# A change to a kernel

A Trainium2 kernel in raw Bass. Each change is traced through the code before it is run; then its result is given, and at the end why.

## The inputs

From the reference program:

~~~python
D_MODEL = 1024
BATCH = 1
SEQ = 512
DEPTH = 2
PLE_DIM = 256
HEAD_DIM = 64
SB_WIDTH = D_MODEL // 4
SB_HEADS = SB_WIDTH // HEAD_DIM
MLA_WIDTH = D_MODEL // 2
MLA_HEADS = MLA_WIDTH // HEAD_DIM
MLA_NOPE_DIM = 64
MLA_ROPE_DIM = 32
MLA_V_DIM = HEAD_DIM
MLA_Q_RANK = 384
MLA_KV_RANK = 256
CONV_WIDTH = D_MODEL // 4
CONV_K = 3
MIX_WIDTH = SB_WIDTH + MLA_WIDTH + CONV_WIDTH
IN_SIZES = (SB_WIDTH, SB_WIDTH, SB_WIDTH,
            MLA_Q_RANK, MLA_KV_RANK, MLA_ROPE_DIM,
            CONV_WIDTH, CONV_WIDTH, CONV_WIDTH)
IN_WIDTH = sum(IN_SIZES)
D_FF = 2816
Q_BLOCK = 128
ROPE_BASE = 10000.0
EPS = 1e-6
NEG_INF = -1e30
N_HEADS_A = 12
N_KV_A = 4
IDX_HEADS = 8
IDX_DIM = 64
IDX_ROPE_DIM = 32
TOPK_MAX = 256
DIL_PATTERNS = ((128, 1), (512, 4), (2048, 16))
HEADS_PER_DIL = 4
N_MEM_HEADS = 4
MEM_TOKENS = 256
D_FF_2 = ((8 * D_MODEL // 3 + 255) // 256) * 256
BLK = 128
ROPE_THETA = 10000.0
NEG = -1e30
A_IN = sum(A_SIZES)
B_IN = sum(B_SIZES)
def setup_inputs(seed=0):
    out = dict(first_inputs(seed))
    for name, value in second_inputs(seed + 1).items():
        if name != "x":
            out[name + "_2"] = value
    return out
def setup_inputs(seed=0):
    import zlib
    import numpy as np
    out = dict(_drawn_inputs(seed))
    spreads = {}
    factors = {'g_mla_q': 6.565,
     'g_mla_kv': 4.512,
     'g_ple_pre': 3.488,
     'l0_norm_mix_2': 7.922,
     'l0_norm_mem_2': 8.0,
     'l0_norm_ffn_2': 7.766,
     'l1_norm_mix_2': 8.0,
     'l1_norm_mem_2': 22.373,
     'l1_norm_ffn_2': 21.551}
    for name, (base, spread) in spreads.items():
        noise = np.random.default_rng([zlib.crc32(name.encode()), seed]).standard_normal(out[name].shape)
        drawn = base * np.exp(spread * noise) if base else spread * noise
        out[name] = __import__('jax').numpy.asarray(drawn.astype(out[name].dtype))
    for name, factor in factors.items():
        out[name] = (out[name] * factor).astype(out[name].dtype)
    return out
~~~

## The kernel

This version passes the check below. Parts that the changes do not touch are left out, as marked.

~~~python
from contextlib import ExitStack, contextmanager
import numpy as np
import concourse.bass as bass
from concourse import mybir
P = 128
D, S, DEPTH = 1024, 512, 2
KD = D // P
QB = S // P
PLE = 256
HD = 64
FF = 2816
KF = FF // P
QR, KVR = 384, 256
KQ, KKV = QR // P, KVR // P
MH, NOPE, ROPE = 8, 64, 32
MQ = NOPE + ROPE
SBH = 4
MEM = 256
# ... lines 19 to 23 left out
NEG = -1e30
TAKEN = -3e38
# ... lines 26 to 36 left out
NV = V_CONV + 6
W_FFN0, W_MIX1, W_FFN1, W_FINAL, W_MEM0, W_MEM1, W_FIRST = range(0, 56, 8)
W_INV = 56
# ... lines 40 to 48 stand in the diff
TWO_PI = 2.0 * np.pi
PI_A = float(np.float32(6.28125))
PI_B = float(int((TWO_PI - PI_A) * 2 ** 20) / 2 ** 20)
PI_C = float(TWO_PI - PI_A - PI_B)
ROUND = 12582912.0
class Counts:
# ... lines 55 to 59 left out
        for i, per in self.loops:
# ... lines 61 to 63 left out
    def full(self, s, k=1):
        self.items[s.name] = self.items.get(s.name, 0) + k
        return self._value(s) + self.credit.get(s.name, 0)
    def room(self, s, k=1):
        self.items[s.name] = self.items.get(s.name, 0) + k
        return self._value(s)
    def now(self, s):
        return self._value(s) + self.credit.get(s.name, 0)
# ... lines 72 to 74 left out
        key = (str(self.e.engine), self.calls)
# ... lines 76 to 81 left out
        per = {s: v - before.get(s, 0) for s, v in self.items.items()}
# ... lines 83 to 85 left out
def program(nc, A, trips):
    ctx = ExitStack()
    at = [-(-nc.sbuf_base // 32) * 32]
# ... lines 89 to 93 left out
    def sb(name, shape, dt=F32, offset=None):
        n = int(np.prod(shape[1:])) * (2 if dt == BF16 else 4)
        o = region(-(-n // 32) * 32) if offset is None else offset
        return nc.alloc_sbuf_tensor_at(name, list(shape), dt, offset=o)
    KB = 1024
    X = sb("X", [P, KD, S])
    HHo, HLo = region(16 * KB), region(16 * KB)
    HH = sb("HH", [P, KD, S], F32R, offset=HHo)
    HL = sb("HL", [P, KD, S], F32R, offset=HLo)
# ... lines 103 to 106 left out
    SQo = region(4 * KB)
    SQ = sb("SQ", [P, 2, S], offset=SQo)
    To = region(4 * KB)
    T = sb("T", [P, 2, S], offset=To)
    MRAW = sb("MRAW", [P, NM], offset=To)
    Yo = region(16 * KB)
    Y = sb("Y", [P, KD, S], offset=Yo)
    GS, US = Y[:, 0:2], Y[:, 2:4]
    cf = sb("cf", [P, NC_F])
    mb = sb("mb", [P, NM], BF16)
    identb = sb("identb", [P, P], BF16)
# ... lines 118 to 125 stand in the diff
    ar = region(88 * KB)
    slot_at += [ar + 72 * KB, ar + 80 * KB]
    raw = [sb(f"raw{j}", [P, TILES * P], offset=o) for j, o in enumerate(slot_at)]
    WL = [sb(f"WL{j}", [P, TILES * P], F32R, offset=o) for j, o in enumerate(slot_at)]
    WH = [sb(f"WH{j}", [P, TILES * P], F32R, offset=o + 4 * KB) for j, o in enumerate(slot_at)]
    HIDH = sb("HIDH", [P, KF, S], F32R, offset=ar)
    HIDL = sb("HIDL", [P, KF, S], F32R, offset=ar + KF * 2 * KB)
    PROJ = sb("PROJ", [P, 20, S], offset=ar)
    QM = sb("QM", [P, MH, S], offset=ar + 40 * KB)
    tabF = sb("tabF", [P, 2, S], offset=ar + 40 * KB)
    tabI = sb("tabI", [P, 2, S], offset=ar + 44 * KB)
# ... lines 137 to 140 left out
    NH = sb("NH", [P, KD, MEM], F32R, offset=ar + 56 * KB)
    NL = sb("NL", [P, KD, MEM], F32R, offset=ar + 64 * KB)
    KVM = sb("KVM", [P, 4, MEM], offset=ar + 72 * KB)
# ... lines 144 to 151 stand in the diff
        OH["mem_" + kind], OL["mem_" + kind] = OH[kind], OL[kind]
    PH = sb("PH", [P, 2, S], F32R, offset=HHo + 12 * KB)
    PL = sb("PL", [P, 2, S], F32R, offset=HLo + 12 * KB)
# ... lines 155 to 160 stand in the diff
    SBL = sb("SBL", [P, 10 * P], offset=Yo + 6 * KB)
    SBW = sb("SBW", [P, 10 * P], offset=Yo + 11 * KB)
    POSI = sb("POSI", [P, S], I32, offset=HLo)
# ... lines 164 to 167 left out
    PA, PB, PC, PD = (ctx.enter_context(nc.psum_tensor(f"ps{x}", [P, 2, S], F32)) for x in "ABCD")
    MS_Y, MS_X = PD[:, 0], PD[:, 1]
    credit = {}
    def sem(name, start=0):
        credit[name] = start
        return ctx.enter_context(nc.semaphore(name))
# ... lines 174 to 194 left out
    pj_done = sem("pj_done", 2)
    vt_ready, vt_done = sem("vt_ready"), sem("vt_done", 2)
    z_ready, zl_ready, zsp_ready, e_ready, w_ready = map(sem, ("z_ready", "zl_ready", "zsp_ready", "e_ready", "w_ready"))
    sbo_ready = sem("sbo_ready")
    cv_ready = sem("cv_ready")
    oh_ready, ol_ready = sem("oh_ready"), sem("ol_ready")
# ... lines 201 to 203 left out
    rot_ready, rot_done = sem("rot_ready"), sem("rot_done", 2)
    s_ready, nm_ready, p_exp, p_norm, pt_ready, pv_done = map(sem, ("s_ready", "nm_ready", "p_exp", "p_norm", "pt_ready", "pv_done"))
    pt_done = sem("pt_done", 2)
    key_shared = sem("key_shared")
# ... lines 208 to 213 stand in the diff
    pos_in, tab_saved = sem("pos_in"), sem("tab_saved")
    tab_arg, tab_ok = sem("tab_arg"), sem("tab_ok")
    out_done = sem("out_done")
    saved = {k: nc.dram_tensor(f"table_{k}", (P, 2, S), F32, kind="Internal").ap() for k in "FI"}
    ident, tri, onen = cf[:, C_ID:C_ID + P], cf[:, C_TRI:C_TRI + P], cf[:, C_ONEN:C_ONEN + P]
# ... lines 219 to 221 left out
    C_CONV, C_SQ, C_SK, C_SV, C_CQ, C_KR = 0, 8, 10, 12, 14, 19
    def mla_rows():
        for c in range(MH // 2):
            for b in range(QB):
                for h in (2 * c, 2 * c + 1):
                    n = (b + 1) * P
                    q = QM[0:MQ, h, b * P:(b + 1) * P]
                    yield h, q, [(PROJ[0:MQ, h, 0:n], mb[:, M_CAUSAL:M_CAUSAL + P], b * P, 0, n)], \
                        [VTM[:, j, h * HD:(h + 1) * HD] for j in range(b + 1)], slice(b * P, (b + 1) * P)
    def dsa_rows():
        for c in range(6):
            for b in range(QB):
                for half in range(2):
                    r = slice(64 * half, 64 * half + 64)
                    kv = 2 * (c // 3) + half
                    n = (b + 1) * P
# ... lines 238 to 255 stand in the diff
                for h in (2 * c, 2 * c + 1):
                    r = slice(64 * (h % 2), 64 * (h % 2) + 64)
                    yield h, PROJ[r, first_q + h // 2, b * P:(b + 1) * P], \
                        [(KVM[r, h // 2, :], None, 0, 0, MEM)], \
                        [values[:, j, h * HD:(h + 1) * HD] for j in range(MB)], slice(b * P, (b + 1) * P)
    CHUNKS = {"dsa": [10, 11, 12, 13, 14, 15] + list(range(10)) + [16, 17], "dil": list(range(IN_DIL))}
    QUERIES = {"dsa": [0, 1, 2, 3, 4, 5, 16, 17], "dil": [0, 1, 6, 7, 12, 13, 18, 19]}
# ... lines 263 to 287 stand in the diff
    def row_width(row):
        return max(seg[-2] + seg[-1] for seg in row[2])
    def groups(blocks):
        return [(g, min(4, blocks - g)) for g in range(0, blocks, 4)]
    def pairs_of(which):
        rows = RAN[which]()
# ... lines 294 to 302 left out
    def v_list(which):
        if which == "sb":
            return [([PROJ[:, C_SV + c, b * P:(b + 1) * P] for b in range(QB)], VT[:, 0, :, c * P:(c + 1) * P]) for c in range(2)]
        if which == "mla":
            return [([PROJ[:, C_SV + c, b * P:(b + 1) * P] for b in range(QB)], VTM[:, :, c * P:(c + 1) * P]) for c in range(4)]
        if which == "dsa":
            return [([PROJ[:, 8 + c, b * P:(b + 1) * P] for b in range(QB)], VT[:, 0, :, c * P:(c + 1) * P]) for c in range(2)]
        if which in ("mem_dsa", "mem_dil"):
            return [([KVM[:, 2 + c, b * P:(b + 1) * P] for b in range(MB)], VMEM[which[4:]][:, :, c * P:(c + 1) * P]) for c in range(2)]
        out = [([PROJ[:, 4 + c, b * P:(b + 1) * P] for b in range(QB)], VT[:, 0, :, c * P:(c + 1) * P]) for c in range(2)]
        for g in (1, 2):
            out += [([PROJ[:, 6 * g + 4 + c, b::QB] for b in range(QB)], VT[:, g, :, c * P:(c + 1) * P]) for c in range(2)]
        return out
# ... lines 316 to 324 left out
    block = ctx.enter_context(nc.Block())
# ... lines 326 to 329 left out
        def load(j, lag):
            v = n.room(piece_used)
            sp.wait_ge(piece_used, v + (AHEAD - lag))
            sp.dma_start(raw[j][:], A["w"][bass.ds(v - 1, 1)].rearrange("a p n -> p (a n)")).then_inc(landed[j], 16)
# ... lines 334 to 379 left out
        def ring(pieces, tiles=TILES):
# ... lines 381 to 384 left out
        def rounds(pieces, tiles=TILES):
# ... lines 386 to 423 left out
    def _(pe):
# ... lines 425 to 431 left out
        def piece(slot, out, hi, lo, tiles, start=True, stop=True, cols=(0, P), first_tile=0, done=piece_used):
# ... lines 433 to 552 left out
        def project_mix():
# ... lines 554 to 558 left out
            with n.loop((IN_A - 6) // 4):
                for p in range(4):
                    pe.wait_ge(pj_done, n.room(pj_done))
                    whole(PA[:, p % 2])
        def project_gates():
            first_pair((PC[:, 0], PC[:, 1]))
            mean_square_x()
            pe.wait_ge(em_done, n.now(em_done))
            for g in range(2, KD):
                if g >= 4:
                    pe.wait_ge(pj_done, n.now(pj_done) + g - 1)
                whole(PA[:, g % 2], RING + g - 2 if g < 4 else None)
            n.room(pj_done, KD)
        def to_tokens(which):
# ... lines 573 to 584 stand in the diff
        def stick_breaking_and_latent_heads():
            def z(u):
                h, b = SB_UNITS[u]
# ... lines 588 to 591 left out
                pe.matmul(sb_bank(b)[:, 0:P], identb[:], mb[:, M_STRICT:M_STRICT + P], start=False, stop=True).then_inc(z_ready, 1)
            def r(u):
                h, b = SB_UNITS[u]
                pe.wait_ge(zsp_ready, n.full(zsp_ready))
                for k in range(b, QB):
                    o = sb_bank(b)[:, (k - b) * P:]
                    mm = pe.matmul(o, tri if k == b else onen, SBL[:, sb_at(k):sb_at(k) + sb_w(k)], start=False,
                                   stop=k == QB - 1, skip_group_check=True)
                mm.then_inc(e_ready, 1)
            def pv(h):
                pe.wait_ge(w_ready, w_base + QB * (h + 1))
                for b in range(QB):
                    o = PD[64 * (h % 2):64 * (h % 2) + 64, h // 2, b * P:S]
                    mm = pe.matmul(o, VT[:, 0, b, h * HD:(h + 1) * HD], SBW[:, sb_at(b):sb_at(b) + sb_w(b)],
# ... lines 606 to 630 left out
        def turn(which):
            pe.wait_ge(vt_done, n.now(vt_done))
            pe.wait_ge(pt_done, n.now(pt_done))
            rotate(rope_list(which))
        def rotate(ropes):
# ... lines 636 to 641 stand in the diff
            pe.wait_ge(rot_done, n.now(rot_done))
            pe.wait_ge(vt_done, n.now(vt_done))
            pe.wait_ge(ol_ready, n.now(ol_ready))
# ... lines 645 to 651 stand in the diff
                    for x, (h, q, segs, values, cols) in enumerate(pairs[j]):
                        qa, key, mask, at_mask, at_key, w = (q, *segs[s]) if q is not None else segs[s]
                        mm = pe.matmul(score_bank(which, 2 * j + x)[:, at_key:at_key + w], qa, key, start=at_key % S == 0,
                                       stop=mask is None, skip_group_check=True)
                for x, (h, q, segs, values, cols) in enumerate(pairs[j]):
                    for seg in segs:
                        mask, at_mask = seg[-4], seg[-3]
                        if mask is not None:
                            mm = pe.matmul(score_bank(which, 2 * j + x)[:, at_mask:at_mask + mask.shape[-1]], identb[:], mask,
                                           start=False, stop=True, skip_group_check=True)
                mm.then_inc(s_ready, 1)
            def turn_pair(j):
                nonlocal turns
                pe.wait_ge(p_norm, n.full(p_norm, 2))
                blocks = [probs(which, 2 * j + x)[:, b * P:(b + 1) * P] for x in range(2) for b in range(len(pairs[j][x][3]))]
                for g, m in groups(len(blocks)):
                    pe.wait_ge(pt_done, n.room(pt_done))
                    for b in range(m):
                        t = pe.transpose(PC[:, turns % 2, b * P:(b + 1) * P], blocks[g + b], ident)
                    t.then_inc(pt_ready, 1)
                    turns += 1
            def weigh(j):
                nonlocal weighed
                if j % 4 == 0 and j >= 8:
                    pe.wait_ge(ol_ready, out_base + j // 4 - 1)
                weighed += len(groups(pair_blocks(pairs[j])))
                pe.wait_ge(pt_done, turned_base + weighed)
                blocks = len(pairs[j][0][3])
                for b in range(blocks):
                    for x, (h, q, segs, values, cols) in enumerate(pairs[j]):
                        o = PD[64 * x:64 * x + 64, (h // 2) % 2, cols]
                        mm = pe.matmul(o, values[b], turned(which, j, x * blocks + b), start=b == 0, stop=b == blocks - 1,
                                       skip_group_check=True)
                mm.then_inc(pv_done, 1)
# ... lines 686 to 695 stand in the diff
            pe.wait_ge(ol_ready, n.now(ol_ready))
            pe.wait_ge(pt_done, n.now(pt_done))
            with n.loop(KD // 4):
# ... lines 699 to 706 left out
        def next_piece(p, between=None):
            pe.wait_ge(pj_done, n.room(pj_done))
# ... lines 709 to 714 left out
        def project_dsa():
            base = n.now(lr_ready)
# ... lines 717 to 792 left out
        for kind in ("dsa", "dil"):
            if kind == "dsa":
# ... lines 795 to 799 left out
                attend("mem_dsa")
                pe.wait_ge(sel_ready, n.full(sel_ready, QB))
                attend("dsa")
# ... lines 803 to 812 stand in the diff
                pe.wait_ge(ol_ready, n.now(ol_ready))
                pe.wait_ge(pt_done, n.now(pt_done))
                for m in range(KD):
# ... lines 816 to 819 left out
                    piece(held, PC[:, m % 2], OH["dil"], OL["dil"], 4, first_tile=4 * (m % 2), done=piece_used if m % 2 else part_done)
# ... lines 821 to 823 left out
    def _(act):
        n = Counts(act, credit, trips)
        def load(dst, src, s):
            act.dma_start(dst, src).then_inc(s, 16)
# ... lines 828 to 840 left out
        def rstd(src, out, size, ready, extra=0.0, w=S):
# ... lines 842 to 869 left out
        def squares(chunks, bank, size, out, extra=0.0, w=S):
# ... lines 871 to 906 left out
        def outputs(pieces, tabs=()):
            if tabs:
                tables_for(ACT.Sin)
            for m in range(KD):
# ... lines 911 to 913 left out
                act.activation(SQ[:, m % 2], PC[:, m % 2], ACT.Square).then_inc(ysq_ready, 1)
                act.activation(Y[:, m], PC[:, m % 2], ACT.Copy).then_inc(out_free, 1)
                if m < 2 * len(tabs):
                    tab = tabs[m // 2][:, m % 2]
                    act.wait_ge(tab_arg, n.full(tab_arg))
                    act.activation(tab, tab, ACT.Sin).then_inc(tab_ok, 1)
                    n.full(tab_ok)
# ... lines 921 to 930 stand in the diff
                e = SBE[:, u % 3, 0:sb_w(b)]
                act.wait_ge(z_ready, n.full(z_ready))
                if u >= 3:
# ... lines 934 to 936 left out
                act.activation(e, e, ACT.Exp, scale=-1.0).then_inc(act_step, 1)
                act.wait_ge(act_step, n.full(act_step))
                act.activation(e, e, ACT.Ln, bias=1.0).then_inc(zl_ready, 1)
            def weight(u):
# ... lines 941 to 944 left out
                act.activation(SBW[:, sb_at(b):sb_at(b) + sb_w(b)], sb_bank(b), ACT.Exp).then_inc(w_ready, 1)
# ... lines 946 to 953 left out
            for c in range(2):
                act.activation(HH[:, c], PD[:, c], ACT.Copy).then_inc(oh_ready, 1)
        def attend(which):
            pairs = pairs_of(which)
# ... lines 958 to 966 stand in the diff
                nonlocal turns
                slots = turned_slots(which)
# ... lines 969 to 979 stand in the diff
                    copy_turned(j - late)
                if j - late > 0 and (j - late) % 4 == 0:
                    c = (j - late - 1) // 4
                    act.wait_ge(pv_done, used_base + j - late)
                    act.activation(OH[which][:, O_AT[which] + c], PD[:, c % 2], ACT.Copy).then_inc(oh_ready, 1)
            n.full(pv_done, len(pairs))
# ... lines 986 to 988 left out
        with n.loop(DEPTH) as layer:
# ... lines 990 to 1012 left out
            for m in range(KD):
                act.wait_ge(pj_done, n.full(pj_done))
# ... lines 1015 to 1021 left out
            residual(lambda k: v_col(V_NEXT + k))
        for kind in ("dsa", "dil"):
            pieces = IN_DSA if kind == "dsa" else IN_DIL
            n.full(piece_used, pieces + 4)
# ... lines 1026 to 1032 stand in the diff
                act.activation(NH[:, k], NRAW[:, k], ACT.Copy, scale=w_col((W_MEM0 if kind == "dsa" else W_MEM1) + k)).then_inc(ch_ready, 1)
            if kind == "dsa":
                act.wait_ge(vt_ready, n.full(vt_ready))
                act.activation(WIT[:], PC[:, 0].rearrange("p (b c) -> p b c", c=P)[:, :, 0:IDXH],
                               ACT.Copy, scale=float(IDXH ** -0.5 * HD ** -0.5)).then_inc(vt_done, 1)
                for i, (b, h) in enumerate(LOGITS):
                    w = (b + 1) * P
# ... lines 1040 to 1049 stand in the diff
            pre_norm((lambda k: w_col(W_MIX1 + k)) if kind == "dsa" else None)
    @block.vector
    def _(dve):
        n = Counts(dve, credit, trips)
        for s in (pj_done, mla_done, rot_done, lr_used):
            dve.sem_inc(s, credit[s.name])
        dve.sem_inc(sq_used, 2)
        dve.sem_inc(pt_done, 2)
        def step(ins):
            ins.then_inc(dve_step, 1)
            dve.wait_ge(dve_step, n.full(dve_step))
# ... lines 1061 to 1189 left out
        def low_of(src, c, which="mla"):
            dve.wait_ge(oh_ready, n.full(oh_ready))
            dve.tensor_tensor(OL[which][:, c], src, OH[which][:, c], ALU.subtract).then_inc(ol_ready, 1)
# ... lines 1193 to 1228 left out
        def share_key():
            dve.wait_ge(rot_done, n.now(rot_done))
            dve.wait_ge(mla_done, n.now(mla_done))
            for h in range(MH):
                ins = dve.tensor_copy(PROJ[NOPE:MQ, h], PROJ[NOPE:MQ, C_KR])
            ins.then_inc(key_shared, 1)
        def attend(which, half_rounds=0):
            pairs = pairs_of(which)
            ahead, late = ahead_of(which)
            done = 0
            def some_of_selection():
                nonlocal done
                if done < half_rounds:
                    half_round(2 * TOPK // 8 - half_rounds + done)
                    done += 1
            def peak(j):
# ... lines 1245 to 1256 stand in the diff
                step(dve.reciprocal(stat[:, at:at + 2, 2:3], stat[:, at:at + 2, 1:2]))
                for x, row in enumerate(pairs[j]):
# ... lines 1259 to 1275 stand in the diff
            dve.scalar_tensor_tensor(out=PROJ[:, m], in0=mix_bank(p) if kind == "dsa" or p < 2 else PA[:, p % 2],
                                     scalar=HD ** -0.5 if m in QUERIES[kind] else 1.0, in1=RS[:],
                                     op0=ALU.mult, op1=ALU.mult).then_inc(pj_done, 1)
            n.full(pj_done)
        def memory_low(kind):
            for k in range(KD):
                dve.wait_ge(ch_ready, n.full(ch_ready))
                dve.scalar_tensor_tensor(out=NL[:, k], in0=NRAW[:, k], scalar=w_col((W_MEM0 if kind == "dsa" else W_MEM1) + k),
                                         in1=NH[:, k], op0=ALU.mult, op1=ALU.subtract).then_inc(cl_ready, 1)
# ... lines 1285 to 1290 left out
        def logit(i):
# ... lines 1292 to 1294 left out
            if h == 0:
                ins = dve.tensor_scalar(score[b][:], T[:, i % 2, 0:w], WIT[:, b, h:h + 1], None, ALU.mult)
# ... lines 1297 to 1337 left out
        for ins in (dve.memset(lnsc[:], float(np.log(MQ ** -0.5))),
                    dve.tensor_copy(mb[:], MRAW[:]), dve.tensor_copy(identb[:], ident)):
# ... lines 1340 to 1380 left out
        for kind in ("dsa", "dil"):
            dve.wait_ge(rs_ready, n.full(rs_ready))
            if kind == "dsa":
# ... lines 1384 to 1408 left out
                selection()
                attend("dsa")
            else:
# ... lines 1412 to 1418 stand in the diff
                    g, c = p // 6, p % 6
                    if g < 3 and c >= 4:
                        turn(ropes[4 * g + 2 * (c - 4):4 * g + 2 * (c - 4) + 2])
# ... lines 1422 to 1429 stand in the diff
        dve.wait_ge(rs_ready, n.full(rs_ready))
        for k in range(KD):
            dve.scalar_tensor_tensor(out=Y[:, k], in0=X[:, k], scalar=w_col(W_FINAL + k), in1=RS[:],
                                     op0=ALU.mult, op1=ALU.mult).then_inc(yb_ready, 1)
def constants():
    cf = np.zeros((P, NC_F), np.float32)
    k = np.arange(P)
    cf[k, C_ID + k] = 1
    cf[:, C_TRI:C_TRI + P] = -(k[:, None] >= k[None, :]).astype(np.float32)
    cf[:, C_ONEN:C_ONEN + P] = -1
    inv = np.zeros((P, 3), np.float32)
    for col, (c, starts, half) in enumerate(((C_PMLA, (NOPE,), ROPE // 2), (C_PFULL, (0, 64), HD // 2), (C_PIDX, (0, 64), 16))):
        f = (np.float32(BASE) ** (-np.arange(half, dtype=np.float32) / np.float32(half))).astype(np.float32)
        for s in starts:
            for i in range(half):
                cf[s + half + i, c + s + i] = -1
# ... lines 1446 to 1460 stand in the diff
    out = np.zeros((PIECES, P, TILES, P), np.float32)
    at = 0
    def put(*parts):
# ... lines 1464 to 1504 left out
    cols = np.concatenate([np.arange(h * HD, (h + 1) * HD) for h in order])
# ... lines 1506 to 1535 left out
def vectors(a, inv):
    cols = lambda g: np.asarray(g).reshape(-1, P).T
    out = []
    for l in range(DEPTH):
        nxt = a["g_ffn1_pre"][l + 1] if l + 1 < DEPTH else a["l0_norm_mix_2"]
        out += [cols(a[k][l]) for k in ("g_ffn1_post", "g_ffn2_post", "g_mix_pre", "g_mix_post", "g_ffn2_pre", "g_ple_pre", "g_ple_post")]
        out += [cols(nxt), cols(a["g_mla_q"][l]), cols(a["g_mla_kv"][l])]
        out += [cols(a["w_conv"][l, k]) for k in range(3)]
    out += [cols(a[k]) for k in ("l0_norm_ffn_2", "l1_norm_mix_2", "l1_norm_ffn_2", "final_norm_2", "l0_norm_mem_2", "l1_norm_mem_2")]
    out += [cols(a["g_ffn1_pre"][0]), inv]
# ... lines 1546 to 1554 stand in the diff
def build(nc, arrays, trips):
    A = {k: nc.dram_tensor(f"in_{k}", v.shape, mybir.dt.from_np(v.dtype), kind="ExternalInput").ap() for k, v in arrays.items()}
    A["out"] = nc.dram_tensor("out_0", (KD, P, S), F32, kind="ExternalOutput").ap()
    program(nc, A, trips)
# ... lines 1559 to 1569 left out
~~~

## The check

Each version is built for the chip and then run in the instruction-level simulator with its race detector on. The run must end, and the outputs must be finite and agree with the reference within bounds. A version can fail by a data race, a semaphore race, a deadlock, NaN or inf, wrong values, a read of memory that it has not written, or a refusal by the build. The simulator fills memory that was never written with NaN and refuses most reads of bytes that still belong to an earlier tile.

## Change 1, to the kernel above

~~~diff
--- before.py
+++ after.py
@@ -40,9 +40,10 @@
 NW = W_INV + 3
 C_ID, C_TRI, C_ONEN, C_PMLA, C_PFULL, C_PIDX = range(0, 6 * P, P)
 NC_F = 6 * P
-M_CAUSAL, M_STRICT, M_DIL16 = 0, P, 2 * P
-NM = 3 * P
-NBAND = QB * S
+M_STRICT, M_BAND, M_CAUSAL, M_DIL16 = 0, P, 2 * P, 3 * P
+NM = 4 * P
+E_TO_BLOCK, E_TO_STEP, E_STEP, E_BLOCK = 0, P, 2 * P, 2 * P + QB
+NE = 2 * P + 2 * QB
 F32, F32R, BF16, I32 = mybir.dt.float32, mybir.dt.float32r, mybir.dt.bfloat16, mybir.dt.int32
 ALU, ACT, AX = mybir.AluOpType, mybir.ActivationFunctionType, mybir.AxisListType
 LOG_EXP = "natural_log_exp_and_others"
@@ -118,8 +119,8 @@
     VALL = sb("VALL", [P, DEPTH * NV + NW])
     VL = sb("VL", [P, NV])
     tabM = sb("tabM", [P, 2, S])
-    zero = sb("zero", [P, 1])
-    epsc, lnsc = sb("epsc", [P, 1]), sb("lnsc", [P, 1])
+    scalars = sb("scalars", [P, 4])
+    zero, epsc, lnsc = (scalars[:, i:i + 1] for i in range(3))
     stat = sb("stat", [P, 8, 4])
     top8 = sb("top8", [P, QB, 8])
     WIT = sb("WIT", [P, QB, IDXH])
@@ -144,8 +145,13 @@
     VT = sb("VT", [P, 3, QB, 4 * HD], offset=ar + 76 * KB)
     VTM = VT[:, 1:3].rearrange("p a b c -> p (a b c)").rearrange("p (b c) -> p b c", b=QB)
     VMEM = {"dsa": sb("VMEMa", [P, MB, 4 * HD], offset=ar + 80 * KB), "dil": sb("VMEMb", [P, MB, 4 * HD], offset=ar + 48 * KB)}
-    band_raw = sb("band_raw", [P, NBAND], offset=ar + 48 * KB)
-    band = sb("band", [P, NBAND], BF16, offset=ar + 44 * KB)
+    exch = sb("exch", [P, NE], offset=ar + 44 * KB)
+    ST = sb("ST", [P, 2, 2, 4 * QB], offset=ar + 44 * KB + 1088)
+    XT = sb("XT", [P, 2, 2, 4 * QB], offset=ar + 44 * KB + 1344)
+    XD = sb("XD", [P, 2, 2, 4 * QB], offset=ar + 44 * KB + 1600)
+    XM = sb("XM", [P, QB, 2 * 4 * QB], offset=ar + 44 * KB + 1856)
+    XN = sb("XN", [P, 2, 4 * QB], offset=ar + 44 * KB + 2368)
+    XF = sb("XF", [P, 2, 4 * QB], offset=ar + 44 * KB + 2496)
     OH = {"dsa": sb("OHa", [P, KD, S], F32R, offset=ar + 56 * KB), "dil": sb("OHb", [P, KD // 2, S], F32R, offset=ar + 56 * KB), "mla": HH}
     OL = {"dsa": sb("OLa", [P, KD, S], F32R, offset=ar + 16 * KB), "dil": sb("OLb", [P, KD // 2, S], F32R, offset=ar + 64 * KB), "mla": HL}
     for kind in ("dsa", "dil"):
@@ -155,6 +161,8 @@
     PRAW = sb("PRAW", [P, 2, S], offset=HLo + 8 * KB)
     NRAW = sb("NRAW", [P, KD, MEM], offset=Yo)
     PR = sb("PR", [P, 8 * S], offset=Yo)
+    PR2 = sb("PR2", [P, 8 * S], offset=HLo)
+    PRM = sb("PRM", [P, 8 * MEM], offset=SQo)
     PRT = {"mla": sb("PRTa", [P, 4 * S], offset=SQo)}
     PRT["dsa"] = PRT["dil"] = PRT["mem_dsa"] = PRT["mem_dil"] = sb("PRTb", [P, 8 * S], offset=HHo)
     SBE = sb("SBE", [P, 3, S], offset=Yo)
@@ -208,6 +216,7 @@
     part_done = sem("part_done")
     lg_ready, lr_ready, lr_used = sem("lg_ready"), sem("lr_ready"), sem("lr_used", 2)
     sel_ready = sem("sel_ready")
+    xm_ready, x_got, x_taken, xd_ready, xe_ready = map(sem, ("xm_ready", "x_got", "x_taken", "xd_ready", "xe_ready"))
     p_in, p_ready = sem("p_in"), sem("p_ready")
     em_done = sem("em_done")
     mem_in, late_in = sem("mem_in"), sem("late_in")
@@ -238,18 +247,22 @@
                     yield 2 * c + half, PROJ[r, c, b * P:(b + 1) * P], \
                         [(PROJ[r, 6 + c // 3, 0:n], SEL[b][:, :], 0, 0, n)], \
                         [VT[:, 0, j, kv * HD:(kv + 1) * HD] for j in range(b + 1)], slice(b * P, (b + 1) * P)
-    def dil_rows():
-        for c in range(2):
-            for b in range(QB):
-                for half in range(2):
-                    h, r = 2 * c + half, slice(64 * half, 64 * half + 64)
-                    q = [PROJ[r, 6 * g + c, b::QB] for g in range(3)]
-                    k = [PROJ[r, 2 + c, :], PROJ[r, 8 + c, b::QB], PROJ[r, 14 + c, b::QB]]
-                    segs = [(q[0], k[0], band[:, b * S:(b + 1) * S], 0, 0, S), (q[1], k[1], mb[:, M_CAUSAL:M_CAUSAL + P], S, S, P),
-                            (q[2], k[2], mb[:, M_DIL16:M_DIL16 + P], S + P, S + P, P)]
-                    hc = slice(h * HD, (h + 1) * HD)
-                    yield h, None, segs, [VT[:, 0, j, hc] for j in range(QB)] + [VT[:, 1, b, hc], VT[:, 2, b, hc]], \
-                        slice(b, S, QB)
+    DIL_PAIRS = [(c, b) for c in range(2) for b in range(QB)]
+    dil_bank = lambda j, x: (PA, PB)[j % 2][:, x]
+    dil_first = lambda b: 0 if b > 0 else P
+    dil_stat = lambda c, b, x: (2 * c + x) * QB + b
+    dil_part = lambda b, g: slice(dil_first(b), 2 * P) if g == 0 else slice(2 * P, S)
+    def dil_probs(j, x):
+        i = 2 * j + x
+        return (PR, PR2)[i // 8][:, i % 8 * S:(i % 8 + 1) * S]
+    def dil_turns(j):
+        b = DIL_PAIRS[j][1]
+        return [(x, k) for x in range(2) for k in range(0 if b > 0 else 1, 4)]
+    def dil_values(c, b, x, k):
+        hc = slice((2 * c + x) * HD, (2 * c + x + 1) * HD)
+        return (VT[:, 0, b - 1 + k, hc], slice(b * P, (b + 1) * P)) if k < 2 else (VT[:, k - 1, b, hc], slice(b, S, QB))
+    dil_turned_at = lambda j, i: (j % 4 * 8 + i) * P
+    dil_turn_bank = lambda t: (PC, PA)[t % 4 // 2][:, t % 2]
     def mem_rows(first_q, values):
         for c in range(2):
             for b in range(QB):
@@ -263,25 +276,21 @@
     PLAIN = 9
     LOGITS = [(b, h) for b in range(1, QB) for h in range(IDXH)]
     EARLY = IN_DSA + 4 - 15
-    RAN = {"mla": lambda: list(mla_rows()), "dsa": lambda: list(dsa_rows()), "dil": lambda: list(dil_rows()),
+    RAN = {"mla": lambda: list(mla_rows()), "dsa": lambda: list(dsa_rows()),
            "mem_dsa": lambda: list(mem_rows(16, VMEM["dsa"])), "mem_dil": lambda: list(mem_rows(18, VMEM["dil"]))}
     O_AT = {"mla": 2, "dsa": 0, "dil": 0, "mem_dsa": 6, "mem_dil": 2}
     def ahead_of(which):
-        return (1, 1) if which == "dil" else (2, 2)
-    def row_at(which):
-        return 2 * S if which == "dil" else S
+        return 2, 3
     def score_bank(which, i):
-        if which == "dil":
-            return (PA, PB)[i % 2][:, :, :].rearrange("p a n -> p (a n)")
         return (PA, PB)[i % 4 // 2][:, i % 2]
     def probs(which, i):
-        w = row_at(which)
-        at = i % (8 * S // w) * w
-        return PR[:, at:at + w]
+        if which == "mem_dil":
+            return PRM[:, i % 8 * MEM:(i % 8 + 1) * MEM]
+        return PR[:, i % 8 * S:(i % 8 + 1) * S]
     def turned_slots(which):
-        return PRT[which].shape[-1] // (2 * row_at(which))
+        return PRT[which].shape[-1] // (2 * S)
     def turned(which, pair, block):
-        at = pair % turned_slots(which) * 2 * row_at(which) + block * P
+        at = pair % turned_slots(which) * 2 * S + block * P
         return PRT[which][:, at:at + P]
     def pair_blocks(pair):
         return len(pair[0][3]) + len(pair[1][3])
@@ -573,12 +582,13 @@
             pe.wait_ge(pj_done, n.now(pj_done))
             pe.wait_ge(rot_done, n.now(rot_done))
             pe.wait_ge(pt_done, n.now(pt_done))
-            for v, (src, dst) in enumerate(v_list(which)):
-                pe.wait_ge(vt_done, n.room(vt_done))
-                bank = PC[:, v % 2]
-                for b, s in enumerate(src):
-                    t = pe.transpose(bank[:, b * P:(b + 1) * P], s, ident)
-                t.then_inc(vt_ready, 1)
+            for v, tokens in enumerate(v_list(which)):
+                to_token(tokens, v)
+        def to_token(tokens, v):
+            pe.wait_ge(vt_done, n.room(vt_done))
+            for b, s in enumerate(tokens[0]):
+                t = pe.transpose(PC[:, v % 2, b * P:(b + 1) * P], s, ident)
+            t.then_inc(vt_ready, 1)
         def latent_norm():
             squares(KQ, out=PB[:, 0])
             squares(KKV, out=PB[:, 1])
@@ -636,6 +646,69 @@
             for v, (src, rows, tab, perm) in enumerate(ropes):
                 pe.wait_ge(rot_done, n.room(rot_done))
                 pe.matmul(PC[0:rows, v % 2], cf[0:rows, perm:perm + rows], src[0:rows], start=True, stop=True).then_inc(rot_ready, 1)
+        def dil_scores():
+            pe.wait_ge(rot_done, n.now(rot_done))
+            pe.wait_ge(pj_done, n.now(pj_done))
+            base = n.now(p_exp)
+            tokens = v_list("mem_dil") + v_list("dil")
+            for j, (c, b) in enumerate(DIL_PAIRS):
+                if j >= 2:
+                    pe.wait_ge(p_exp, base + 2 * (j - 2) + 2)
+                rows = [slice(0, 64), slice(64, 128)]
+                near = slice(b * P - P if b > 0 else 0, (b + 1) * P)
+                for x, r in enumerate(rows):
+                    pe.matmul(dil_bank(j, x)[:, dil_first(b):2 * P], PROJ[r, c, b * P:(b + 1) * P], PROJ[r, 2 + c, near],
+                              start=True, stop=False, skip_group_check=True)
+                for g in (1, 2):
+                    for x, r in enumerate(rows):
+                        pe.matmul(dil_bank(j, x)[:, (1 + g) * P:(2 + g) * P], PROJ[r, 6 * g + c, b::QB], PROJ[r, 6 * g + 2 + c, b::QB],
+                                  start=False, stop=False, skip_group_check=True)
+                for x in range(2):
+                    pe.matmul(dil_bank(j, x)[:, dil_first(b):2 * P], identb[:], mb[:, M_BAND + dil_first(b):M_CAUSAL + P],
+                              start=False, stop=True, skip_group_check=True)
+                    mm = pe.matmul(dil_bank(j, x)[:, 2 * P:S], identb[:], mb[:, M_CAUSAL:M_DIL16 + P],
+                                   start=False, stop=True, skip_group_check=True)
+                mm.then_inc(s_ready, 1)
+                to_token(tokens[j], j)
+            n.full(p_exp, 2 * len(DIL_PAIRS))
+        def dil_exchange():
+            pe.wait_ge(xm_ready, n.full(xm_ready))
+            pe.matmul(MS_X[:, 0:P], exch[:, E_TO_STEP:E_TO_STEP + P], XM[:].rearrange("p r n -> p (r n)"), start=True, stop=False,
+                      skip_group_check=True)
+            for b in range(QB):
+                r = slice(32 * b, 32 * b + 32)
+                mm = pe.matmul(MS_X[:, P + 32 * b:P + 32 * b + 32], exch[r, E_TO_BLOCK:E_TO_BLOCK + P],
+                               ST[r, 1].rearrange("p k n -> p (k n)"), start=False, stop=b == QB - 1, skip_group_check=True)
+            mm.then_inc(x_got, 1)
+        def dil_weigh():
+            base, out_base = n.now(pt_done), n.now(ol_ready)
+            turns, weighed = 0, 0
+            for j in range(len(DIL_PAIRS) + 2):
+                if j < len(DIL_PAIRS):
+                    blocks = dil_turns(j)
+                    pe.wait_ge(p_norm, n.full(p_norm, 2))
+                    for g, m in groups(len(blocks)):
+                        pe.wait_ge(pt_done, base + max(turns - 3, 0))
+                        for i, (x, k) in enumerate(blocks[g:g + m]):
+                            t = pe.transpose(dil_turn_bank(turns)[:, i * P:(i + 1) * P], dil_probs(j, x)[:, k * P:(k + 1) * P], ident)
+                        t.then_inc(pt_ready, 1)
+                        turns += 1
+                if j >= 2:
+                    c, b = DIL_PAIRS[j - 2]
+                    blocks = dil_turns(j - 2)
+                    if j == 2:
+                        pe.wait_ge(ol_ready, out_base)
+                    weighed += len(groups(len(blocks)))
+                    pe.wait_ge(pt_done, base + weighed)
+                    for i in sorted(range(len(blocks)), key=lambda i: (blocks[i][1], blocks[i][0])):
+                        x, k = blocks[i]
+                        v, cols = dil_values(c, b, x, k)
+                        at = dil_turned_at(j - 2, i)
+                        mm = pe.matmul(PD[64 * x:64 * x + 64, c, cols], v, PRT["dil"][:, at:at + P], start=b == 0 and k == 1,
+                                       stop=b == QB - 1 and k == 3, skip_group_check=True)
+                    mm.then_inc(pv_done, 1)
+            n.room(pt_done, turns)
+            n.full(ol_ready, 2)
         def attend(which):
             pairs = pairs_of(which)
             ahead, late = ahead_of(which)
@@ -645,7 +718,7 @@
             exp_base, out_base, turned_base = n.now(p_exp), n.now(ol_ready), n.now(pt_done)
             turns, weighed = 0, 0
             def scores(j):
-                if j >= ahead:
+                if j >= ahead or which == "mem_dil":
                     pe.wait_ge(p_exp, exp_base + 2 * (j - ahead) + 2)
                 last = len(pairs[j][0][2]) - 1
                 for s in range(last + 1):
@@ -686,10 +759,14 @@
             for j in range(len(pairs) + late + 1):
                 if j < len(pairs):
                     scores(j)
+                if which == "mem_dil" and j == 1:
+                    dil_exchange()
+                if which == "mem_dil" and j == 6:
+                    pe.wait_ge(x_taken, n.full(x_taken))
+                if 0 <= j - late < len(pairs):
+                    turn_pair(j - late)
                 if j - late - 1 >= 0:
                     weigh(j - late - 1)
-                if 0 <= j - late < len(pairs):
-                    turn_pair(j - late)
             n.full(p_exp, 2 * len(pairs))
             n.full(ol_ready, len(pairs) // 4)
         def out_projection(which, normed=True):
@@ -803,10 +880,9 @@
             else:
                 project_dil()
                 memory_heads()
-                to_tokens("mem_dil")
-                to_tokens("dil")
-                attend("dil")
+                dil_scores()
                 attend("mem_dil")
+                dil_weigh()
             if kind == "dsa":
                 out_projection("dsa", False)
             else:
@@ -921,10 +997,44 @@
                     if m == 2 * len(tabs) - 1:
                         tables_for(LOG_EXP)
         def to_tokens(which):
-            for v, (src, dst) in enumerate(v_list(which)):
-                act.wait_ge(vt_ready, n.full(vt_ready))
-                bank = PC[:, v % 2, 0:len(src) * P].rearrange("p (b c) -> p b c", c=P)
-                act.activation(dst, bank, ACT.Copy).then_inc(vt_done, 1)
+            for v, tokens in enumerate(v_list(which)):
+                to_token(tokens, v)
+        def to_token(tokens, v):
+            src, dst = tokens
+            act.wait_ge(vt_ready, n.full(vt_ready))
+            bank = PC[:, v % 2, 0:len(src) * P].rearrange("p (b c) -> p b c", c=P)
+            act.activation(dst, bank, ACT.Copy).then_inc(vt_done, 1)
+        def dil_exponentials():
+            tokens = v_list("mem_dil") + v_list("dil")
+            for j, (c, b) in enumerate(DIL_PAIRS):
+                act.wait_ge(nm_ready, n.full(nm_ready))
+                for x in range(2):
+                    at = dil_stat(c, b, x)
+                    for g in range(2):
+                        part = dil_part(b, g)
+                        ins = act.activation(dil_probs(j, x)[:, part], dil_bank(j, x)[:, part], ACT.Exp, bias=ST[:, g, 0, at:at + 1],
+                                             accum_out=ST[:, g, 1, at:at + 1])
+                    ins.then_inc(p_exp, 1)
+                to_token(tokens[j], j)
+        def dil_exchange():
+            act.wait_ge(xd_ready, n.full(xd_ready))
+            act.activation(XD[:], XD[:], ACT.Exp).then_inc(xe_ready, 1)
+        def dil_weigh():
+            used_base, turns = n.now(pv_done), 0
+            for j in range(len(DIL_PAIRS) + 2):
+                if j < len(DIL_PAIRS):
+                    if j >= 4:
+                        act.wait_ge(pv_done, used_base + j - 3)
+                    for g, m in groups(len(dil_turns(j))):
+                        at = dil_turned_at(j, g)
+                        act.wait_ge(pt_ready, n.full(pt_ready))
+                        act.activation(PRT["dil"][:, at:at + m * P], dil_turn_bank(turns)[:, 0:m * P], ACT.Copy).then_inc(pt_done, 1)
+                        turns += 1
+                if j >= 2 and (j - 1) % 4 == 0:
+                    c = (j - 2) // 4
+                    act.wait_ge(pv_done, used_base + j - 1)
+                    act.activation(OH["dil"][:, c], PD[:, c], ACT.Copy).then_inc(oh_ready, 1)
+            n.full(pv_done, len(DIL_PAIRS))
         def stick_breaking():
             def log1p(u):
                 h, b = SB_UNITS[u]
@@ -958,9 +1068,10 @@
             ahead, late = ahead_of(which)
             used_base, turns = n.now(pv_done), 0
             def exponentials(j):
-                act.wait_ge(nm_ready, n.full(nm_ready))
                 for x, row in enumerate(pairs[j]):
                     i, w = 2 * j + x, row_width(row)
+                    if x == 0:
+                        act.wait_ge(nm_ready, n.full(nm_ready, 2))
                     act.activation(probs(which, i)[:, 0:w], score_bank(which, i)[:, 0:w], ACT.Exp, bias=stat[:, i % 8, 0:1],
                                    accum_out=stat[:, i % 8, 1:2]).then_inc(p_exp, 1)
             def copy_turned(j):
@@ -969,11 +1080,13 @@
                 if j >= slots:
                     act.wait_ge(pv_done, used_base + j - slots + 1)
                 for g, m in groups(pair_blocks(pairs[j])):
-                    at = j % slots * 2 * row_at(which) + g * P
+                    at = j % slots * 2 * S + g * P
                     act.wait_ge(pt_ready, n.full(pt_ready))
                     act.activation(PRT[which][:, at:at + m * P], PC[:, turns % 2, 0:m * P], ACT.Copy).then_inc(pt_done, 1)
                     turns += 1
             for j in range(len(pairs) + late + 1):
+                if which == "mem_dil" and j == 3:
+                    dil_exchange()
                 if j < len(pairs):
                     exponentials(j)
                 if 0 <= j - late < len(pairs):
@@ -1026,7 +1139,7 @@
             n.full(pj_done, pieces + 4)
             load(NRAW[:], A["mem"], mem_in)
             load(tabF[:], saved["F"], late_in)
-            load(*((tabI[:], saved["I"]) if kind == "dsa" else (band_raw[:], A["band"])), late_in)
+            load(*((tabI[:], saved["I"]) if kind == "dsa" else (exch[:], A["exch"])), late_in)
             act.wait_ge(mem_in, n.full(mem_in, 16))
             squares([NRAW[:, k] for k in range(KD)], MS_Y, D, YSS, w=MEM)
             for k in range(KD):
@@ -1040,10 +1153,15 @@
                     act.wait_ge(lg_ready, n.full(lg_ready))
                     act.wait_ge(lr_used, n.room(lr_used))
                     act.activation(T[:, i % 2, 0:w], PB[:, i % 2, 0:w], ACT.Relu).then_inc(lr_ready, 1)
-            to_tokens("mem_" + kind)
-            to_tokens(kind)
-            for which in ("mem_dsa", "dsa") if kind == "dsa" else ("dil", "mem_dil"):
-                attend(which)
+            if kind == "dsa":
+                to_tokens("mem_dsa")
+                to_tokens("dsa")
+                attend("mem_dsa")
+                attend("dsa")
+            else:
+                dil_exponentials()
+                attend("mem_dil")
+                dil_weigh()
             n.full(piece_used, KD if kind == "dsa" else KD // 2)
             pre_norm(lambda k: w_col((W_FFN0 if kind == "dsa" else W_FFN1) + k))
             ffn(False)
@@ -1245,12 +1363,8 @@
                 at = 2 * j % 8
                 w = row_width(pairs[j][0])
                 dve.wait_ge(s_ready, n.full(s_ready))
-                if which == "dil":
-                    dve.tensor_reduce(stat[:, at, 0:1], score_bank(which, 0)[:, 0:w], AX.X, ALU.max, negate=True)
-                    ins = dve.tensor_reduce(stat[:, at + 1, 0:1], score_bank(which, 1)[:, 0:w], AX.X, ALU.max, negate=True)
-                else:
-                    ins = dve.tensor_reduce(stat[:, at:at + 2, 0:1], (PA, PB)[j % 2][:, :, 0:w], AX.X, ALU.max, negate=True)
-                ins.then_inc(nm_ready, 1)
+                dve.tensor_reduce(stat[:, at:at + 2, 0:1], (PA, PB)[j % 2][:, :, 0:w], AX.X, ALU.max,
+                                  negate=True).then_inc(nm_ready, 2)
             def normalize(j):
                 at = 2 * j % 8
                 dve.wait_ge(p_exp, n.full(p_exp, 2))
@@ -1259,17 +1373,65 @@
                     p = probs(which, 2 * j + x)[:, 0:row_width(row)]
                     dve.tensor_scalar(p, p, stat[:, at + x, 2:3], None, ALU.mult).then_inc(p_norm, 1)
             for j in range(len(pairs) + late + 1):
+                if which == "mem_dil" and j in (1, 2, 4):
+                    (dil_spread, dil_gather, dil_factors)[(1, 2, 4).index(j)]()
                 some_of_selection()
-                if ahead == 1 and 0 < j <= len(pairs):
-                    normalize(j - 1)
                 if j < len(pairs):
                     peak(j)
                 some_of_selection()
-                if ahead == 2 and 0 < j <= len(pairs):
+                if 0 < j <= len(pairs):
                     normalize(j - 1)
                 if j - late > 0 and (j - late) % 4 == 0:
                     c = (j - late - 1) // 4
                     low_of(PD[:, c % 2], O_AT[which] + c, which)
+        def dil_peaks():
+            for j, (c, b) in enumerate(DIL_PAIRS):
+                both = ST[:, :, 0].rearrange("p g (h b) -> p h g b", b=QB)[:, 2 * c:2 * c + 2, :, b:b + 1]
+                banks = (PA, PB)[j % 2][:, :, :].rearrange("p x (g n) -> p x g n", g=2)
+                dve.wait_ge(s_ready, n.full(s_ready))
+                if b > 0:
+                    dve.tensor_reduce(both, banks, AX.X, ALU.max, negate=True).then_inc(nm_ready, 1)
+                else:
+                    dve.tensor_reduce(both[:, :, 0], banks[:, :, 0, P:2 * P], AX.X, ALU.max, negate=True)
+                    dve.tensor_reduce(both[:, :, 1], banks[:, :, 1], AX.X, ALU.max, negate=True).then_inc(nm_ready, 1)
+        def dil_spread():
+            dve.wait_ge(p_exp, n.full(p_exp, 2 * len(DIL_PAIRS)))
+            for r in range(QB):
+                ins = dve.tensor_scalar(XM[:, r], ST[:, 0].rearrange("p k n -> p (k n)"), exch[:, E_STEP + r:E_STEP + r + 1], None, ALU.mult)
+            ins.then_inc(xm_ready, 1)
+        def dil_gather():
+            dve.wait_ge(x_got, n.full(x_got))
+            for layout, src, col in ((1, MS_X[:, 0:P], E_BLOCK), (0, MS_X[:, P:2 * P], E_STEP)):
+                got = src.rearrange("p (a k h n) -> p a k h n", a=QB, k=2, h=4)
+                out = XT[:, layout].rearrange("p k (h a) -> p a k h", a=QB)
+                for i in range(QB):
+                    one = exch[:, col + i:col + i + 1]
+                    if i == 0:
+                        ins = dve.tensor_scalar(out, got[:, :, :, :, i], one, None, ALU.mult)
+                    else:
+                        ins = dve.scalar_tensor_tensor(out=out, in0=got[:, :, :, :, i], scalar=one, in1=out, op0=ALU.mult, op1=ALU.add)
+                    step(ins)
+            dve.sem_inc(x_taken, 1)
+            step(dve.tensor_tensor(XN[:], ST[:, :, 0], XT[:, :, 0], ALU.min))
+            dve.tensor_tensor(XD[:, 0], XN[:], ST[:, :, 0], ALU.subtract)
+            dve.tensor_tensor(XD[:, 1], XN[:], XT[:, :, 0], ALU.subtract).then_inc(xd_ready, 1)
+        def dil_factors():
+            dve.wait_ge(xe_ready, n.full(xe_ready))
+            step(dve.tensor_tensor(XN[:], XD[:, 0], ST[:, :, 1], ALU.mult))
+            step(dve.tensor_tensor(XF[:], XD[:, 1], XT[:, :, 1], ALU.mult))
+            step(dve.tensor_tensor(XN[:], XN[:], XF[:], ALU.add))
+            step(dve.reciprocal(XN[:], XN[:]))
+            step(dve.tensor_tensor(XF[:], XD[:, 0], XN[:], ALU.mult))
+        def dil_normalize():
+            for j, (c, b) in enumerate(DIL_PAIRS):
+                for x in range(2):
+                    at = dil_stat(c, b, x)
+                    for g in range(2):
+                        p = dil_probs(j, x)[:, dil_part(b, g)]
+                        ins = dve.tensor_scalar(p, p, XF[:, g, at:at + 1], None, ALU.mult)
+                    ins.then_inc(p_norm, 1)
+            for c in range(2):
+                low_of(PD[:, c], c, "dil")
         def take(kind, p):
             m = CHUNKS[kind][p]
             dve.wait_ge(piece_used, n.full(piece_used))
@@ -1412,7 +1574,6 @@
                 for p in range(4):
                     take(kind, p)
                 dve.wait_ge(late_in, n.full(late_in, 32))
-                dve.tensor_copy(band[:], band_raw[:])
                 ropes = rope_list("dil")
                 for p in range(4, IN_DIL):
                     take(kind, p)
@@ -1422,8 +1583,9 @@
                 memory_low(kind)
                 for c in range(4):
                     take_memory(c)
-                attend("dil")
+                dil_peaks()
                 attend("mem_dil")
+                dil_normalize()
             plain_residual((1, 1) if kind == "dsa" else (0, 1), lambda k: w_col((W_FFN0 if kind == "dsa" else W_FFN1) + k))
             ffn(False)
             plain_residual((3, 3), (lambda k: w_col(W_MIX1 + k)) if kind == "dsa" else None)
@@ -1446,15 +1608,17 @@
                 cf[s + i, c + s + half + i] = 1
                 inv[s + i, col] = inv[s + half + i, col] = f[i]
     m = np.zeros((P, NM), np.float32)
-    band = np.zeros((P, NBAND), np.float32)
+    exch = np.zeros((P, NE), np.float32)
     q, key = k[:, None], k[None, :]
     m[:, M_CAUSAL:M_CAUSAL + P] = np.where(key <= q, 0, NEG)
+    m[:, M_BAND:M_BAND + P] = np.where(key >= q, 0, NEG)
     m[:, M_STRICT:M_STRICT + P] = np.where(key > q, 0, NEG)
     m[:, M_DIL16:M_DIL16 + P] = np.where((key <= q) & ((q - key) % 4 == 0), 0, NEG)
-    for b in range(QB):
-        d = QB * q + b - np.arange(S)[None, :]
-        band[:, b * S:(b + 1) * S] = np.where((d >= 0) & (d <= 128), 0, NEG)
-    return cf, inv, m, band
+    exch[:, E_TO_BLOCK:E_TO_BLOCK + P] = q % 32 == key // 4
+    exch[:, E_TO_STEP:E_TO_STEP + P] = q // 4 == key % 32
+    exch[:, E_STEP:E_STEP + QB] = q % QB == np.arange(QB)[None, :]
+    exch[:, E_BLOCK:E_BLOCK + QB] = q // 32 == np.arange(QB)[None, :]
+    return cf, inv, m, exch
 def tiles(w, m, width=P):
     return w[:, m * P:m * P + width].reshape(-1, P, width).transpose(1, 0, 2)
 def weight_stream(a):
@@ -1546,9 +1710,9 @@
     return np.ascontiguousarray(np.concatenate(out, 1))
 def lay_out(a):
     chunks = lambda x: np.ascontiguousarray(x.T.reshape(-1, P, x.shape[0]).transpose(1, 0, 2))
-    cf, inv, masks, band = constants()
+    cf, inv, masks, exch = constants()
     p = a["p"][:, 0]
-    return {"x": chunks(a["x"][0]), "w": weight_stream(a), "vec": vectors(a, inv), "cf": cf, "mask": masks, "band": band,
+    return {"x": chunks(a["x"][0]), "w": weight_stream(a), "vec": vectors(a, inv), "cf": cf, "mask": masks, "exch": exch,
             "pos": np.ascontiguousarray(np.broadcast_to(a["positions"], (P, S))),
             "pos2": np.ascontiguousarray(np.broadcast_to(a["positions_2"], (P, S))),
             "mem": chunks(a["mem_2"][0]), "p": np.stack([chunks(p[l]) for l in range(DEPTH)])}
~~~

### Trace

1. Hunks in order.
- Mask constants: four masks in `MRAW`/`mb`, and new `E_*` offsets.
- `zero, epsc, lnsc` become columns of `scalars`.
- `exch, ST, XT, XD, XM, XN, XF` replace the bands at ar+44K.
- New `PR2` (HLo) and `PRM` (SQo). Five new semaphores.
- `dil_rows` is replaced by pair helpers. `ahead_of` becomes (2,3).
- PE: `to_token`, `dil_scores`, `dil_exchange`, `dil_weigh`. `attend` turns before it weighs.
- ACT and DVE: matching functions. `nm_ready` now counts by 2 in `attend`.
- The host builds `exch` instead of `band`.

2. Bytes. `exch` is 264*4 = 1056, ending below 1088. `ST` ends at 1344, `XT` at 1600, `XD` at 1856, `XM` at 2368, `XN` at 2496 and `XF` at 2624. All lie between `tabF` (40K to 44K) and `VMEMb` (48K). `tabI` shares 44K but is loaded only for dsa. `MRAW` is 2 KiB inside a 4 KiB region. `PRM` is 8 KiB over `SQ` and `T`, which are adjacent regions. Permanent growth is about 256 B for `mb`, less what `scalars` saves; the total cannot be formed.

3. `late=3` for mla, dsa and memory. Is a probability slot overwritten early? `exponentials(j)` reuses pair j-4. ACT in trip j-1 ran `copy_turned(j-4)`, which waited on `pt_ready` after those transposes. For j=4, pair 0 was copied in trip 3, so it is exact. `stat` also holds four pairs, and `normalize(j-4)` is earlier on DVE, after `p_exp`.

4. Does turning before weighing lock up with mla's two `PRTa` slots? PE turn j needs at most the copies of pair j-1. ACT copy j-1 needs `pv_done` j-2, thus weigh j-3, already issued. No cycle. On the last trip of a memory `attend` (eight pairs, j=11) PE weighs pair 7 and ACT waits for eight `pv_done`. This fits.

5. `dil_scores`, j=0 (c=0, b=0): start=True on columns 128:256 of PA bank x, then groups 1 and 2 at 256:384 and 384:512 with clear bits, so they overwrite. Masks: M_CAUSAL at 128:256, then causal and DIL16. For b=1 the mask is BAND plus CAUSAL: distance q+128-k ≤ 128 gives k ≥ q, the host's condition. Pair j waits `base+2(j-2)+2`, so pair 2 waits for pair 0's exponentials on PA. Rows 0:64 and 64:128 go to separate banks.

6. Tokens: 2 memory plus 6 dil lists make 8, equal to the pairs. PE waits `vt_done` room, and ACT copies after each pair's exponentials. The dropped `pt_done` wait matters only for PC; the dsa output projection already waited `pt_done`, and `pj_done` and `rot_done` are waited at the head.

7. Memory scores after dil. For j=0 the wait is exp_base-2 = 14 increments, pair 6, the last PA user. For j=1 it is 16, pair 7 on PB. This closes on `or which == "mem_dil"`.

8. Statistics. `ST` index (2c+x)*4+b covers all 16 entries for both groups, maxima and sums, so no NaN enters `XM`. To step layout: out[p,r] = ST0[4(p%32)+r], with block p//32 chosen by `E_BLOCK`; token 4p+r matches. To block layout: rows 32b+p//4, residue p%4 by `E_STEP`; token 128b+p matches. `XN` is the minimum of negated maxima, `XD` is m-M, and `XF[:,g]` = exp(m-M)/total. The algebra is right, and each dependent DVE op is stepped.

9. Order of the exchange. DVE trip 1 waits all 16 dil `p_exp`, then raises `xm_ready`; PE after `scores(1)` uses it. DVE trip 2 waits `x_got`, ACT trip 3 waits `xd_ready`, DVE trip 4 waits `xe_ready`. ACT trip 2 needs `peak(2)`, which follows the gather, itself fed by PE trip 1. No cycle. PD bank 1 is first reused by weigh(4) in PE trip 8; `x_taken` is waited at trip 6. Weigh(0) in trip 4 uses bank 0.

10. Could the exchange matmuls collide? Rows 0:32, 32:64, 64:96 and 96:128 are four row tiles, all writing PD bank 1 in every quadrant with no wait between. The Trainium skill's PSUM page says such row-tile writes can raise a collision on the chip. They write disjoint columns on one in-order queue. The check runs in the simulator; whether its detector separates row tiles is not shown. This stays the open risk. Start partition 96 is among the tile positions 0/32/64/96.

11. Flags there: start=True on the first 128 columns clears the bank, and the later columns overwrite. The stop flag only on the last piece has `skip_group_check`, as in `r(u)`.

12. `dil_weigh`. Turn t uses one of four banks and waits base+t-3, so t=4 waits for copy 0. PA is free, since `p_norm` follows DVE's memory `p_exp` waits. b=0 has 6 blocks in groups 4+2; the others have 4+4. The PRT index maximum is 31, filling 4096 columns. ACT reuses slot j%4 after `pv_done` j-3; memory readers ended with its wait for eight.

13. PV accumulation. The first write is k=1 at b=0, start=True once per 64-partition half. Block columns 0:128 get bits, then step columns 0::4 add where set and overwrite elsewhere. For b=1, k=0 onto 128:256 adds where step columns already wrote. The sum over k and b is complete. PD is free by `ol_ready` out_base. Pair 4 starts bank 1 while ACT reads bank 0.

14. Probabilities: b=0 never reads 0:128, because `dil_turns` starts at k=1. `PR2` overwrites HL after the projections, by s_ready, nm_ready, then ACT. `PRM` over `T` follows DVE's `logit` reads by the same chain. VT now lives until the end of `dil_weigh`, while weight slots at ar+72K and ar+80K overlap it; SP's gating lines are left out.

15. Operands: `tensor_reduce` writes [P,2,2,1] from two banks; the gather ops use one PSUM input with at most three free dims. GpSimd is not used. `nm_ready` by 2 is matched by `full(nm_ready, 2)`.

16. Weighing: layouts, counts and PSUM bits agree. Remaining risks are the row tiles in one bank, the unseen SP gate over VT, and a small space growth. The riskiest new access is the exchange through PD bank 1, closed against reuse by the `x_taken` wait at trip 6. The forecast is a pass, with a data race next.

Verdict before the run: it passes the check (chance of passing: 71 in 100).

### Result

The version failed with a data race.

~~~text
PsumBankConflict: PSUM bank conflict (core 0): PE WRITE(psD) and the earlier PE WRITE(psD) both use PSUM bank 7, partitions 0-31, and nothing orders them: the earlier instruction is PE instruction #12522 and engine PE is only synchronized with PE instructions through #12518. PSUM collision: two Tensor Engine matmuls from different row tiles (stationary operands at SBUF partitions 0 and 32, tiling mode 32x128) write the same PSUM bank quadrant (partitions 0-127 and 0-127) without ordering. The PE array runs different row tiles of one tiling mode concurrently; on trn2 this is NRT error 1004 (PSUM_COLLISION) at 4 or more fp32 columns per matmul and silently wrong sums at 1-2 columns.
Prior Instruction I-9107 :  PE Matmult out=[dt.float32@psD_set+640:[[1024, 128], [1, 32]]] in=[dt.float32@ST_110_set+32:[[64, 32], [1, 32]], dt.float32@exch_109_set:[[264, 32], [1, 128]]] start_tensor_calc=False stop_tensor_calc=False tile_size=(32, 128) tile_position=(0, 0) 
Current Instruction I-9108 :  PE Matmult out=[dt.float32@psD_set+672:[[1024, 128], [1, 32]]] in=[dt.float32@ST_110_set+2080:[[64, 32], [1, 32]], dt.float32@exch_109_set+8448:[[264, 32], [1, 128]]] start_tensor_calc=False stop_tensor_calc=False tile_size=(32, 128) tile_position=(32, 0) 
~~~

## Trying a fix

Step 10 names it. I-9107 and I-9108 are `dil_exchange` pieces b=0 and b=1: `ST`/`exch` row tiles (0, 0) and (32, 0), writing `psD` columns 640 and 672. PE completion must order each successive piece; `x_got` supplies this, with `dil_gather` counting all four.

~~~diff
--- before.py
+++ after.py
@@ -680,5 +680,6 @@
                 mm = pe.matmul(MS_X[:, P + 32 * b:P + 32 * b + 32], exch[r, E_TO_BLOCK:E_TO_BLOCK + P],
                                ST[r, 1].rearrange("p k n -> p (k n)"), start=False, stop=b == QB - 1, skip_group_check=True)
-            mm.then_inc(x_got, 1)
+                mm.then_inc(x_got, 1)
+                pe.wait_ge(x_got, n.full(x_got))
         def dil_weigh():
             base, out_base = n.now(pt_done), n.now(ol_ready)
@@ -1401,5 +1402,5 @@
             ins.then_inc(xm_ready, 1)
         def dil_gather():
-            dve.wait_ge(x_got, n.full(x_got))
+            dve.wait_ge(x_got, n.full(x_got, QB))
             for layout, src, col in ((1, MS_X[:, 0:P], E_BLOCK), (0, MS_X[:, P:2 * P], E_STEP)):
                 got = src.rearrange("p (a k h n) -> p a k h n", a=QB, k=2, h=4)
~~~

Each row tile completes before PE issues the next, so no two can meet in bank 7. PE waits for 1, 2, 3 and 4 of its own increments, and DVE waits for 4, so neither count can deadlock. No space or new semaphore is needed. The main risk is a hidden fault later on, above all weight loads over `VT`, whose gate is among the left-out lines. Chance of passing: 76 in 100.

The patched version passed the check.

The run confirms that waiting on `x_got` between the pieces closes the fault; the version was not run on a chip. It is a cure that gives up the row tiles' overlap. The wait after the fourth piece adds unneeded order. The order is needed only while the four pieces stay row tiles in one bank: one 128-partition matmul over statistics masked by `E_BLOCK`, as `XM` is masked by `E_STEP`, would avoid row tiles. The feared gate over `VT`, guessed from left-out lines, showed no fault.

## Why change 1 failed

The deciding rule covers the bank and quadrant, so disjoint columns do not help. The Trainium skill's PSUM page states it: different row tiles may not access one bank at the same time, and software must order them. Before the change no such exchange existed, because one softmax in `dil_rows` covered all three segments of a row.

A chip would be harmed too. The same page measured error 1004 from 4 fp32 columns per matmul, and each of these writes 32.

The trace in hindsight. Step 10 found the place and then let it go. It set against the missing wait that "They write disjoint columns on one in-order queue". Neither point protects, since queue order does not keep different row tiles from running at once.

The step also left open "whether its detector separates row tiles" and kept it as "the open risk", yet step 16 still forecast a pass, although the check is stated to fail on races. The slice `32 * b`, the 128 stationary columns that make each output cover all 128 partitions, and the missing `wait_ge` were all printed, so b = 0 and b = 1 alone settled it.

Step 11 examined the flags of the same four matmuls, which have no bearing on the collision. Step 16 named the `x_taken` wait as the closing line. That wait orders later users of the bank and orders nothing inside the exchange. The index algebra of step 8 agrees with the code on a recount, and the patched version, which keeps it, gave values within bounds.

To carry over. When matmuls take their operands from different partition slices, such as those at 0, 32, 64 and 96, check which PSUM bank and quadrants each one writes. Writes from two row tiles of one tiling mode into one bank and quadrant need a wait for completion between them, even with disjoint columns on the one TensorE queue. Row tiles that write separate banks, as the two halves in `dil_scores` do, need no such wait.
